# A change to a kernel

A Trainium2 kernel in raw Bass. Each change is traced through the code before it is run; then its result is given, and at the end why.

## The inputs

From the reference program:

~~~python
D_MODEL = 1024
BATCH = 1
SEQ = 1024
DEPTH = 2
N_MEM = 256
EPS = 1e-6
MLA_HEADS = 8
MLA_NOPE = 64
MLA_ROPE = 32
MLA_V = 64
MLA_Q_RANK = 256
MLA_KV_RANK = 128
ROPE_THETA = 10000.0
Q_BLOCK = 128
SSM_HEADS = 4
SSM_HEADDIM = 64
SSM_INNER = SSM_HEADS * SSM_HEADDIM
SSM_GROUPS = 2
SSM_STATE = 64
SSM_CONV = 4
SSM_CHUNK = 128
SSM_XBC = SSM_INNER + 2 * SSM_GROUPS * SSM_STATE
LRU_WIDTH = 256
LRU_BLOCKS = 4
LRU_BLOCK = LRU_WIDTH // LRU_BLOCKS
LRU_CONV = 4
LRU_C = 8.0
MEM_HEADS = 4
MEM_HEAD_DIM = D_MODEL // MEM_HEADS
D_FF = 4 * D_MODEL
MLA_OUT = MLA_HEADS * MLA_V
MIX_WIDTH = MLA_OUT + SSM_INNER + LRU_WIDTH
IN_SPLITS = (
    MLA_Q_RANK,
    MLA_KV_RANK,
    MLA_ROPE,
    SSM_INNER,
    SSM_INNER,
    SSM_GROUPS * SSM_STATE,
    SSM_GROUPS * SSM_STATE,
    SSM_HEADS,
    LRU_WIDTH,
    LRU_WIDTH,
)
D_IN_PROJ = sum(IN_SPLITS)
kernel_name = "hymba_mla_ssd_rglru_trunk"
~~~

The reference program's inputs, by name, type and shape:

~~~text
x: float32 [1, 1024, 1024]
mem: float32 [1, 256, 1024]
positions: int32 [1, 1024]
mix_norm_g: float32 [2, 1024]
w_in: float32 [2, 1024, 1700]
mla_q_norm_g: float32 [2, 256]
mla_kv_norm_g: float32 [2, 128]
mla_w_uq: float32 [2, 256, 768]
mla_w_ukv: float32 [2, 128, 1024]
mla_out_g: float32 [2, 512]
ssm_conv_w: float32 [2, 4, 512]
ssm_conv_b: float32 [2, 512]
ssm_dt_bias: float32 [2, 4]
ssm_a_log: float32 [2, 4]
ssm_d: float32 [2, 4]
ssm_norm_g: float32 [2, 256]
lru_conv_w: float32 [2, 4, 256]
lru_conv_b: float32 [2, 256]
lru_w_a: float32 [2, 4, 64, 64]
lru_b_a: float32 [2, 4, 64]
lru_w_i: float32 [2, 4, 64, 64]
lru_b_i: float32 [2, 4, 64]
lru_lambda: float32 [2, 256]
lru_out_g: float32 [2, 256]
w_out: float32 [2, 1024, 1024]
xattn_norm_g: float32 [2, 1024]
mem_norm_g: float32 [2, 1024]
w_mq: float32 [2, 1024, 1024]
w_mk: float32 [2, 1024, 1024]
w_mv: float32 [2, 1024, 1024]
w_mo: float32 [2, 1024, 1024]
mlp_norm_g: float32 [2, 1024]
w_mlp1: float32 [2, 1024, 4096]
w_mlp2: float32 [2, 4096, 1024]
final_norm_g: float32 [1024]
~~~

## The kernel

This version passes the check below. Parts that the changes do not touch are left out, as marked.

~~~python
from contextlib import ExitStack
import numpy as np
import concourse.bass as bass
from concourse import mybir
F32 = mybir.dt.float32
F32R = mybir.dt.float32r
I32 = mybir.dt.int32
BF16 = mybir.dt.bfloat16
ALU = mybir.AluOpType
ACT = mybir.ActivationFunctionType
AX = mybir.AxisListType
P = 128
DEPTH = 2
T = 1024
HT = 512
NBLK = T // P
D = 1024
DC = D // P
# ... lines 19 to 63 left out
def side_tasks():
    out = []
    for c in range(PAIRS):
# ... lines 67 to 75 left out
        for step, kind, i in plan:
            if kind == "RB" and i < 0:
                continue
# ... lines 79 to 82 left out
SIDE_NO = {(kind, i): n for n, (_, kind, i) in enumerate(SIDE)}
SHORT_BANKS = {0: 7, 1: 1, 2: 3, 3: 7, 4: 1, 5: 3}
SIDE_BANK = [SHORT_BANKS.get(step % (2 * NBLK), 7) if step < UNITS else 7 for step, _, _ in SIDE]
def last_in(bank, end):
    return max((no for no in range(end) if SIDE_BANK[no] == bank), default=None)
def sides_before(step):
    return sum(at < step for at, _, _ in SIDE)
# ... lines 90 to 92 left out
def act_reads(no):
    return sum(kind in BY_ACT for _, kind, _ in SIDE[:no + 1])
def dve_reads(no):
    return sum(kind in BY_DVE for _, kind, _ in SIDE[:no + 1])
# ... lines 97 to 123 left out
        self.eng, self.sem, self.n = eng, sem, 0
# ... lines 125 to 135 left out
def trunk(nc, xT, memT, posb, ropec, small, final_g, wt, wv, wh, lruw, outT):
    ctx = ExitStack()
    base = 16512
    K = 1024
    def at(name, offset, shape, dt=F32):
        return nc.alloc_sbuf_tensor_at(name, shape, dt, offset=base + offset, align_bytes=4)
    def sem(name):
        return ctx.enter_context(nc.semaphore(name))
    with ctx:
        A, B, RAW = 32 * K, 96 * K, 160 * K
# ... lines 146 to 148 left out
        CST = G2 + 8256
        x = at("x", 0, [P, DC, T])
        hA = at("hA", A, [P, 2, DC, T], F32R)
        hB = at("hB", B, [P, 2, DC, T], F32R)
        hT = at("hT", A, [P, 4, 2, 4, HT], F32R)
        hTf = at("hTf", A, [P, 4, 2, 4, HT])
        mu = [at(f"mu{j}", B + (4 * j + 2) * K, [P, HT]) for j in range(2)]
        qT = [[at(f"qT{c}{h}", A + (8 * c + 4 * h) * K, [P, T]) for h in range(2)] for c in range(2)]
        kT = [[at(f"kT{c}{h}", A + (16 + 8 * c + 4 * h) * K, [P, T]) for h in range(2)] for c in range(2)]
        y_mla = at("y_mla", A + 32 * K, [P, 4, T])
        v_tok = at("v_tok", A + 48 * K, [P, NBLK, HEADS * DV])
# ... lines 160 to 174 left out
        xv = at("xv", B + 40 * K, [P, 2, D])
        memg = at("memg", B + 48 * K, [P, 2, DC, NMEM], F32R)
        hAf = at("hAf", A, [P, 2, DC, T])
        xpT = [at("xpT", B + 48 * K, [P, 8, HT])[:, :, :], hAf[:, 1, :, HT:T]]
        mixed = hB[:, :, :, :].rearrange("p a k t -> p (a k) t")
        raw_early = at("raw_early", A, [P, 2, TILE])
        w_early = at("w_early", A + 16 * K, [P, 2, TILE], F32R)
# ... lines 182 to 220 left out
        ones = at("ones", o + 256, [P, 1])
# ... lines 222 to 233 left out
        ps = ctx.enter_context(nc.psum_tensor("ps", [P, 8, HT], F32))
# ... lines 235 to 243 left out
        fin_g = at("fin_g", CST + 1728, [P, DC])
        rc = at("rc", CST + 1760, [P, 3])
        att_h = at("att_h", o + 824, [P, NBLK, SH], F32R)
        cst_r = sem("constants_r")
        ld_p, cst, red_done, tab_done, pst = (
            sem(n) for n in ("ld_positions", "constants", "angles", "rope_table", "table_stored"))
        ld_x = [sem(f"ld_x{i}") for i in range(5)]
        X_GROUPS = ((0, 1), (1, 2), (2, 4), (4, 6), (6, 8))
# ... lines 252 to 257 stand in the diff
        ld_small, ld_wv, ld_lru, ld_rope, ld_mem = (
            sem(n) for n in ("ld_small", "ld_wv", "ld_lru", "ld_rope", "ld_mem"))
        ld_wh = [sem(f"ld_wh{i}") for i in range(2)]
        raw_ready = [sem(f"raw_ready{i}") for i in range(2)]
        raw_free = [sem(f"raw_free{i}") for i in range(2)]
        w_ready = [sem(f"w_ready{i}") for i in range(2)]
        t_ready = [sem(f"t_ready{i}") for i in range(2)]
        t_free = [sem(f"t_free{i}") for i in range(2)]
# ... lines 266 to 297 left out
        SCALE = 1.0 / float(np.sqrt(DQ))
# ... lines 299 to 306 left out
        def last_unit2(n):
            return n % 8, n // 8, 4 + n % 4
        def cols_of(half):
            return slice(half * HT, (half + 1) * HT)
# ... lines 311 to 315 left out
        with nc.Block() as block:
            @block.gpsimd
            def _(pool):
                pool.memset(ones[:, :], 1.0)
# ... lines 320 to 337 left out
                pool.tensor_copy(ones_r[:, :], ones[:, :]).then_inc(cst_r, 1)
                pool.tensor_copy(tri_gt_r[:, :], tri_gt[:, :]).then_inc(cst_r, 1)
            @block.scalar
            def _(act):
                act.wait_ge(cst, 2)
                act.wait_ge(cst_r, 2)
                act.activation(root[:, 0:1], ones[:, :], ACT.Copy)
            @block.tensor
            def _(pe):
# ... lines 347 to 349 left out
            def _(dve):
                dve.wait_ge(cst, 2)
                dve.wait_ge(cst_r, 2)
            for layer in range(DEPTH):
                first_layer, last_layer = layer == 0, layer == DEPTH - 1
                @block.sync
                def _(sp):
# ... lines 357 to 363 left out
                    if first_layer:
# ... lines 365 to 370 left out
                        for half in range(2):
                            rows, tokens = slice(half * NOPE, (half + 1) * NOPE), cols_of(half)
# ... lines 373 to 400 left out
                    for c in range(1, PAIRS):
# ... lines 402 to 404 left out
                        elif c == 2:
# ... lines 406 to 437 left out
                        sp.wait_ge(blk_free[i], here(blk_free[i], 2))
                        load_second(0, 1, j, i)
                    with sp.Fori(1, NFB) as b:
                        for h in range(2):
                            load_first(b, h, b * 4 + (2 * h - 1))
                            for j, i in enumerate(W2_BLK):
                                sp.wait_ge(blk_free[i], here(blk_free[i], b * 4 + 2 * h))
# ... lines 445 to 453 stand in the diff
                def _(pool):
                    if not first_layer:
                        pool.wait_ge(blk_free[1], here(blk_free[1], 0))
                    for s in range(2):
                        pool.sem_inc(raw_free[s], 1)
                    def split(r, s, used, n):
                        pool.wait_ge(raw_ready[s], here(raw_ready[s], r * 16 + 16))
                        pool.wait_ge(used, here(used, n))
                        pool.tensor_tensor(wsp[:, s, 0, :], raw[:, s, :], ones[:, 0:1].to_broadcast([P, TILE]),
# ... lines 463 to 483 left out
                    def ssd_inputs(h):
                        if h:
                            pool.wait_ge(side_ps, here(side_ps, SIDE_NO["EA", h - 1] + 1))
                        for part, a in enumerate((att_h, att_l)):
                            pool.tensor_tensor(aU[part][:, :, :], tri_le[:, :].unsqueeze(1).to_broadcast([P, SH, P]),
                                               a[:, h, :].bitcast(F32).unsqueeze(2).to_broadcast([P, SH, P]), ALU.mult)\
# ... lines 490 to 498 left out
                    def rope_add(head):
# ... lines 500 to 507 left out
                        pool.tensor_tensor(q[NOPE:DQ, :], q[NOPE:DQ, :], turned[NOPE:DQ, :], ALU.add).then_inc(q_rope, 1)
# ... lines 509 to 513 left out
                    def y_square(hf):
# ... lines 515 to 522 left out
                        pool.tensor_tensor(acc[:, cols], acc[:, cols], ysq[:, :], ALU.add).then_inc(y_acc, 1)
                    def split_early(s, dst):
                        pool.wait_ge(raw_ready[s], here(raw_ready[s], R_OUT * 16 + 16))
                        pool.tensor_tensor(dst[:, 0, :], raw_early[:, s, :], ones[:, 0:1].to_broadcast([P, TILE]),
# ... lines 527 to 587 left out
                    def split_op(i, slot, fill):
                        pool.tensor_tensor(ring[:, slot, 0, :], blk(i), ones[:, 0:1].to_broadcast([P, HT]),
# ... lines 590 to 606 left out
                    with pool.Fori(1, NFP) as f:
# ... lines 608 to 623 left out
                        sums(1, 2, 2, 3, ALU.add)
# ... lines 625 to 635 left out
                        pool.wait_ge(p_done, here(p_done, f * 7 - 4))
                        split_op(1, 2, f * 3 - 1)
                        pool.sem_inc(blk_free[1], 1)
                        for j, (done, fill) in enumerate(((5, f * 3), (6, f * 3), (7, f * 3), (4, f * 2))):
                            pool.wait_ge(blk_ready[W2_BLK[j]], here(blk_ready[W2_BLK[j]], f * 32 + 16))
                            pool.wait_ge(p_done, here(p_done, f * 7 - 7 + done))
                            split_op(W2_BLK[j], j, fill)
                            pool.sem_inc(blk_free[W2_BLK[j]], 1)
# ... lines 644 to 655 stand in the diff
                        w_hi = wsp[:, s, 0, :].rearrange("p (k m) -> p k m", m=width)
                        w_lo = wsp[:, s, 1, :].rearrange("p (k m) -> p k m", m=width)
                        n = min(cols, HT)
                        last = None
                        for at_k, k in list(enumerate(order or range(nk)))[part_of or slice(None)]:
                            if hooks:
                                hooks(at_k)
                            for w, part in ((w_hi, 0), (w_hi, 1), (w_lo, 0)):
# ... lines 664 to 678 left out
                    def means(i, src, bank):
                        pe.wait_ge(sum_ready, here(sum_ready, i + 1))
                        for half in range(2):
                            last = pe.matmul(ps[:, bank + half, :], ones[:, 0:1].to_broadcast([P, P]), src[:, cols_of(half)],
# ... lines 683 to 704 left out
                    def part_of_first(s, w_part, a, ready):
                        for k in range(DC):
# ... lines 707 to 709 left out
                            for half in range(2):
                                last = pe.matmul(ps[:, 2 * s + half, :], w, hA[:, a, k, cols_of(half)],
# ... lines 712 to 762 left out
                    for n in range(6):
                        if n < 2:
                            project_k(0, n, 4 + n).then_inc(ip_ps, 1)
                            continue
                        if n == 2:
                            pe.wait_ge(sp_v, here(sp_v, 3))
                        elif n == 4:
# ... lines 770 to 785 left out
                    def side(kind, i):
# ... lines 787 to 797 left out
                        elif kind == "K":
                            project_k(i // 2, i % 2, bank).then_inc(side_ps, 1)
                        elif kind == "EL":
                            pe.wait_ge(m_aU, here(m_aU, 2 * i + 2))
                            of_terms(tri_gt_r[:, :])
                        elif kind == "EA":
                            of_terms(ones_r[:, 0:1].to_broadcast([P, P]))
                        elif kind == "CB":
# ... lines 806 to 808 left out
                        elif kind == "TR":
# ... lines 810 to 812 left out
                        elif kind == "Y":
# ... lines 814 to 828 left out
                        else:
                            pe.wait_ge(r_inv, here(r_inv, i + 1))
                            for b in range(4):
                                for hh in range(2):
                                    last = pe.matmul(ps[hh * DV:(hh + 1) * DV, bank, b * P:(b + 1) * P],
                                                     rinv[:, hh, b:b + 1].to_broadcast([P, DV]),
# ... lines 835 to 873 left out
                    def qk_ready(n):
# ... lines 875 to 879 left out
                        elif n == 1:
                            pe.wait_ge(q_rope, here(q_rope, 2))
                        elif n % (2 * NBLK) == 0:
# ... lines 883 to 912 left out
                    for j, (src, bank) in enumerate(((sq, 4), (ss, 6), (acc, 0))):
# ... lines 914 to 918 left out
                        elif j == 2:
                            pe.wait_ge(s_exp, here(s_exp, UNITS))
                            pe.wait_ge(y_acc, here(y_acc, 2 * PAIRS))
                        for half in range(2):
                            last = pe.matmul(ps[:, bank + half, :], ones[:, 0:1].to_broadcast([P, P]), src[:, cols_of(half)],
# ... lines 924 to 954 left out
                    pe.matmul(ps[:, 6, 0:NMEM], ones[:, 0:1].to_broadcast([P, P]), rs[:, 0:NMEM],
# ... lines 956 to 1006 left out
                    for n, (kind, c) in enumerate(X_TILES):
                        if n == 1:
                            means(N_XA, ss, 6)
                        elif n == 2:
                            pe.wait_ge(mg_lo, here(mg_lo, 1))
                        elif n == 3:
# ... lines 1013 to 1038 left out
                    def xoutput(k):
# ... lines 1040 to 1042 left out
                        elif k >= DC + 2 or 2 <= k < DC:
# ... lines 1044 to 1068 left out
                    for s in range(2):
                        pe.wait_ge(w_ready[s], here(w_ready[s], R_MLP * 2 + 2))
                        pe.wait_ge(t_free[s], here(t_free[s], U_MLP + 1))
                        if s == 0:
# ... lines 1073 to 1075 left out
                            continue
                        w = wsp[:, s, :, :].rearrange("p a (k m) -> p a k m", m=P)
                        for half in range(2):
                            for k in range(DC):
                                for part, a in ((0, 0), (0, 1), (1, 0)):
                                    last = pe.matmul(ps[:, 2 + half, :], w[:, part, k, :], hB[:, a, k, cols_of(half)],
# ... lines 1082 to 1090 left out
                    def plain(rows, half):
                        return lambda a, k: hB[:, a, 4 * rows + k, cols_of(half)]
                    def summed(j):
                        return lambda a, k: hT[:, j, a, k, :]
                    def second_unit(n, place=unit2):
                        m, half, bank = place(n)
                        w = ring[:, m // 2, :, :].rearrange("p a (k m) -> p a k m", m=2 * P)
                        for k in range(2):
                            for part, h in ((0, hmh), (0, hml), (1, hmh)):
                                last = pe.matmul(ps[:, bank, :], w[:, part, k, (m % 2) * P:(m % 2 + 1) * P],
                                                 h[k][:, cols_of(half)],
# ... lines 1102 to 1132 left out
                    def pair_units(f):
                        for n in range(16):
# ... lines 1135 to 1137 left out
                            if n in (0, 2, 8):
                                pe.wait_ge(op_ready[unit2(n)[0] // 2], here(op_ready[unit2(n)[0] // 2], f * 6 + 2))
                            elif n == 10:
                                pe.wait_ge(op_ready[3], here(op_ready[3], f * 4 + 2))
                            second_unit(n)
                    with pe.Fori(1, NFP - 1 if last_layer else NFP) as f:
                        pair_products(f)
                        pair_units(f)
# ... lines 1146 to 1158 stand in the diff
                    for n in range(16):
                        if n in (0, 8):
                            pe.wait_ge(hm_lo, here(hm_lo, f * 4 + 2 + n // 4))
                        pe.wait_ge(x_add, here(x_add, f * 16 + (n - 3)))
                        if n in (0, 2, 4):
                            pe.wait_ge(op_ready[n // 2], here(op_ready[n // 2], f * 6 + 2))
# ... lines 1165 to 1171 stand in the diff
                def _(act):
                    link = Chain(act, cha)
                    link.restart()
                    def softplus_a(i, v, e, l):
                        act.wait_ge(sp_v, here(sp_v, 2 * i + 1))
                        link(act.activation(e, v, ACT.Abs))
                        link(act.activation(e, e, ACT.Exp, scale=-1.0))
                        act.activation(l, e, ACT.Ln, bias=ones[:, 0:1]).then_inc(sp_a, 1)
                    def log_mean(out, sums, width):
                        return act.activation(out, sums, ACT.Ln, bias=epsc[:, 0:1], scale=1.0 / width)
                    def rstd(out, sums, width):
                        link(log_mean(sums, sums, width))
                        return act.activation(out, sums, ACT.Exp, scale=-0.5)
                    def rstd_of(i, width, bank, out=None):
                        act.wait_ge(mean_ps, here(mean_ps, i + 1))
                        return rstd(banks(bank) if out is None else out, banks(bank), width)
                    act.wait_ge(ld_small, here(ld_small, 16))
                    if first_layer:
                        act.wait_ge(raw_ready[0], 16)
                        act.activation(wsp[:, 0, 0, :], raw[:, 0, :], ACT.Copy).then_inc(w_ready[0], 1)
                    else:
                        act.wait_ge(p_done, here(p_done, -1))
                    for k in range(DC):
# ... lines 1195 to 1198 left out
                        act.activation(hA[:, 0, k, :], x[:, k, :], ACT.Copy, scale=g("mix_g", k)).then_inc(h_hi, 1)
                    for k in range(DC):
                        if k >= 2:
                            act.wait_ge(sq_used, here(sq_used, k - 1))
                        elif k == 0 and not first_layer:
                            act.wait_ge(u_done, here(u_done, 0))
                        act.activation((sq, rs)[k % 2][:, :], x[:, k, :], ACT.Square).then_inc(sq_ready, 1)
                    link(act.activation(aneg[:, :], g("a_log", 0, SH), ACT.Exp))
                    softplus_a(0, spt[:, 0, :], spt[:, 1, :], c8[:, 0, :])
                    rstd_of(N_MIX, D, 6, rs[:, :]).then_inc(bc_done, 1)
# ... lines 1209 to 1214 left out
                    for bank in (4, 6):
                        act.activation(banks(bank), banks(bank), ACT.Exp, scale=-0.5).then_inc(norm_done, 1)
# ... lines 1217 to 1219 left out
                    def lru_act(ch):
# ... lines 1221 to 1227 left out
                        link(act.activation(lr[:, 2, :], lr[:, 0, :], ACT.Exp, scale=c8[:, 1, ch:ch + 1]))
                        act.activation(lr[:, 0, :], lr[:, 0, :], ACT.Tanh, scale=c8[:, 0, ch:ch + 1]).then_inc(lru_a, 1)
# ... lines 1230 to 1245 left out
                    def keep_k(c, half, bank, done):
                        cols = slice(half * HT, (half + 1) * HT)
                        for hh in range(2):
                            ins = act.activation(kT[c % 2][hh][0:NOPE, cols], ps[hh * NOPE:(hh + 1) * NOPE, bank, :], ACT.Copy)
                            if hh or done is ip_a:
                                ins.then_inc(done, 1)
                    def keep_q(head, half, bank, done):
                        cols = slice(half * HT, (half + 1) * HT)
                        act.activation(qT[(head // 2) % 2][head % 2][0:NOPE, cols], ps[0:NOPE, bank, :], ACT.Copy,
                                       scale=SCALE).then_inc(done, 1)
                    for n in range(6):
# ... lines 1257 to 1261 left out
                        if n == 1:
                            act.wait_ge(k_rot, here(k_rot, 1))
                            for hh in range(2):
                                act.activation(kT[0][hh][NOPE:DQ, :], ss[NOPE:DQ, :], ACT.Copy).then_inc(k_rope, 1)
                    smooth(3)
                    for b in range(NBLK):
                        act.wait_ge(v_ps, here(v_ps, b + 1))
                        act.activation(v_tok[:, b, :], ps[:, V_BANK[b], :], ACT.Copy).then_inc(v_done, 1)
                    def probs(n):
# ... lines 1271 to 1274 left out
                        act.activation(prob[:, n % 2, 0:w], banks(2 * (n % 2))[:, 0:w], ACT.Exp,
                                       bias=stat(nmx, n), accum_out=stat(esum, n)).then_inc(s_exp, 1)
                    def side_act(kind, i):
# ... lines 1278 to 1282 left out
                        elif kind == "K":
                            keep_k(i // 2, i % 2, bank, side_a)
                        elif kind == "EL":
# ... lines 1286 to 1288 left out
                            act.activation(EL[:, :, :].rearrange("p h t -> p (h t)"), ps[:, bank, :], ACT.Exp).then_inc(side_a, 1)
                        elif kind == "EA":
                            if i:
                                act.wait_ge(m_st, here(m_st, i))
                            act.activation(EA[:, :, :].rearrange("p h t -> p (h t)"), ps[:, bank, :], ACT.Exp).then_inc(side_a, 1)
                        else:
                            if i:
                                act.wait_ge(y_done, here(y_done, i))
                            act.activation(rbs[:, :], ps[:, bank, :], ACT.Copy).then_inc(side_a, 1)
                    def keep_probs_T(n):
# ... lines 1299 to 1301 left out
                        for part, j0 in enumerate(range(0, i + 1, 4)):
# ... lines 1303 to 1305 left out
                            act.activation(probT[hh][:, j0:j0 + w, (i % 2) * P:(i % 2 + 1) * P],
                                           ps[:, 4 + m % 2, 0:w * P].rearrange("p (j t) -> p j t", t=P),
                                           ACT.Copy).then_inc(pt_sb, 1)
# ... lines 1309 to 1327 left out
                    def mix_scale(j):
                        act.activation(logs[j], logs[j], ACT.Exp, scale=-0.5).then_inc(mix_rstd, 1)
                    def mix_high(n, src):
                        act.wait_ge(mix_n, here(mix_n, n + 1))
                        act.activation(mixed[:, MIX_SLOT[0][MIX_ORDER[2 + n]], :], src, ACT.Copy).then_inc(mix_hi, 1)
# ... lines 1333 to 1340 left out
                    def residual_act(i, u, hdst, gain, done):
                        for s in range(2):
                            m = i * 2 + s
                            act.wait_ge(t_free[s], here(t_free[s], i + u + 2))
                            act.activation(hdst[:, 0, m, :],
                                           x[:, m, :], ACT.Copy,
                                           scale=g(gain, m)).then_inc(h_hi, 1)
# ... lines 1348 to 1350 left out
                    for i in range(DC // 2):
# ... lines 1352 to 1357 left out
                        elif i == 1:
                            act.wait_ge(mem_col, here(mem_col, 1))
                            rstd(ps[:, 6, 0:NMEM], ps[:, 6, 0:NMEM], D).then_inc(mem_rstd, 1)
                    act.wait_ge(mg_v, here(mg_v, 1))
                    act.activation(memg[:, 0, :, :], mem_s[:, :, :], ACT.Copy).then_inc(mg_hi, 1)
                    def high(n):
# ... lines 1364 to 1366 left out
                        act.activation(wsp[:, s, 0, :], raw[:, s, :], ACT.Copy).then_inc(w_ready[s], 1)
                    rstd_of(N_XA, D, 6, rs[:, :]).then_inc(bc_done, 1)
                    high(2)
                    high(3)
                    for n, (kind, c) in enumerate(X_TILES):
                        if 2 <= n < len(X_TILES) - 2:
                            high(n + 2)
                        if kind == "k":
                            act.wait_ge(x_done, here(x_done, n + 1))
                            act.activation(xk[:, c, :], ps[:, 4 + c % 2, 0:NMEM], ACT.Copy).then_inc(xk_done, 1)
                        elif kind == "v" and c % 4 == 3:
                            act.wait_ge(x_done, here(x_done, n + 1))
                            act.activation(xv[:, :, (c // 4) * HT:(c // 4 + 1) * HT], ps[:, 6:8, :], ACT.Copy)\
                                .then_inc(mv_done, 1)
                    def xexp(i):
                        act.wait_ge(xs_max, here(xs_max, i + 1))
                        for hd in range(XH):
                            ins = act.activation(xprob[:, i % 2, hd, :],
                                                 ps[:, 2 * (i % 2) + hd // 2, (hd % 2) * NMEM:(hd % 2 + 1) * NMEM],
                                                 ACT.Exp, bias=nmx[:, i % 2, hd:hd + 1], scale=XSCALE,
                                                 accum_out=rsum[:, i % 2, hd:hd + 1])
                        ins.then_inc(xs_exp, 1)
                    def xout_hi(k):
                        n, c = k // DC, k % DC
                        act.wait_ge(xo_ps, here(xo_ps, k + 1))
                        act.activation(hA[:, 0, c, n * HT:(n + 1) * HT], ps[:, 6 + k % 2 if k < DC else 4 + k % 4, :],
                                       ACT.Copy).then_inc(xo_hi, 1)
                    xexp(0)
                    xexp(1)
                    for i in range(NBLK):
                        act.wait_ge(xpt_ps, here(xpt_ps, i + 1))
                        act.activation(xpT[i // 4][:, :, (i % 4) * P:(i % 4 + 1) * P], banks(4).rearrange("p (c t) -> p c t", t=P),
                                       ACT.Copy).then_inc(xpt_sb, 1)
# ... lines 1400 to 1408 left out
                    for k in range(4):
                        act.activation(hTf[:, 0, 1, k, :], x[:, k, HT:T], ACT.Copy, scale=g("mlp_g", k)).then_inc(ty, 1)
                    def high_sums(k, part=slice(0, 4)):
                        for n, j in list(enumerate((2, 0, 1, 3)))[part]:
                            act.wait_ge(tv, here(tv, 4 * k + n + 1))
                            act.activation(hT[:, j, 0, k, :], hTf[:, j, 1, k, :], ACT.Copy).then_inc(thi, 1)
                    high_sums(0)
                    rstd_of(N_MLP, D, 4, rs[:, :]).then_inc(bc_done, 1)
                    high_sums(1)
                    high_sums(2, slice(0, 2))
                    def hidden_hi(n, bank, k, half):
# ... lines 1420 to 1423 left out
                        act.activation(hmh[k][:, cols_of(half)], t, ACT.Copy).then_inc(hm_hi, 1)
# ... lines 1425 to 1427 left out
                    hidden_hi(4, 3, 1, 1)
                    high_sums(3)
                    with act.Fori(1, NFP) as f:
                        act.wait_ge(p_done, here(p_done, f * 7 - 6))
                        act.activation(mu[0][:, :], ps[:, 0, :], ACT.Copy).then_inc(p1_kept, 1)
                        act.wait_ge(u_done, here(u_done, f * 16))
                        for n, (bank, k, half) in enumerate(((1, 0, 0), (2, 1, 0), (3, 1, 1), (1, 0, 1))):
                            hidden_hi(f * 4 + (n + 1), bank, k, half)
# ... lines 1436 to 1450 stand in the diff
                    link.restart()
                    def first_credits():
                        for s in range(2):
                            dve.sem_inc(t_free[s], 1)
                    def softplus_v(i, out, v, e, l):
                        dve.wait_ge(sp_a, here(sp_a, i + 1))
                        n = out.shape[-1]
                        at_t = lr[:, 2, :]
                        u, w = (at_t[:, 128:128 + n], at_t[:, 192:192 + n])
                        link(dve.tensor_scalar(u, e, 1.0, None, ALU.add))
                        link(dve.tensor_scalar(w, u, -1.0, None, ALU.add))
# ... lines 1462 to 1464 left out
                        link(dve.tensor_tensor(w, w, l, ALU.add))
                        link(dve.scalar_tensor_tensor(out, v, 0.0, w, ALU.max, ALU.add))
# ... lines 1467 to 1477 left out
                    dve.tensor_tensor(ss[:, :], sq[:, :], rs[:, :], ALU.add).then_inc(sq_used, 2)
                    for k in range(2, DC):
                        dve.wait_ge(sq_used, here(sq_used, k))
                        dve.wait_ge(sq_ready, here(sq_ready, k + 1))
                        dve.tensor_tensor(ss[:, :], ss[:, :], (sq, rs)[k % 2][:, :], ALU.add).then_inc(sq_used, 1)
# ... lines 1483 to 1486 left out
                    if first_layer:
# ... lines 1488 to 1490 left out
                        link(dve.tensor_scalar(turn[:, :], ang[:, :], float(1 / (2 * np.pi)), rc[:, 1:2], ALU.mult, ALU.add))
                        link(dve.tensor_scalar(turn[:, :], turn[:, :], 12582912.0, None, ALU.add))
                        link(dve.tensor_scalar(turn[:, :], turn[:, :], -12582912.0, None, ALU.add))
                        link(dve.scalar_tensor_tensor(red[:, :], turn[:, :], -TWO_PI[0], ang[:, :], ALU.mult, ALU.add))
                        link(dve.scalar_tensor_tensor(red[:, :], turn[:, :], -TWO_PI[1], red[:, :], ALU.mult, ALU.add))
                        link(dve.scalar_tensor_tensor(red[:, :], turn[:, :], -TWO_PI[2], red[:, :], ALU.mult, ALU.add))
                        link(dve.tensor_scalar(red[:, :], red[:, :], rc[:, 2:3], None, ALU.add))
# ... lines 1498 to 1507 left out
                    def conv(t, out, w, b):
                        take(t, stage[:, 3:3 + T])
                        link(dve.tensor_scalar(out, stage[:, 3:3 + T], w[3], b, ALU.mult, ALU.add))
                        for k in (2, 1, 0):
                            ins = dve.scalar_tensor_tensor(out, stage[:, k:k + T], w[k], out, ALU.mult, ALU.add)
# ... lines 1513 to 1520 left out
                    link(dve.tensor_tensor(sq[:, :], sq[:, :], lr[:, 0, :], ALU.add))
# ... lines 1522 to 1538 left out
                    link(dve.tensor_tensor(ss[NOPE:DQ, :], ss[NOPE:DQ, :], q_tmp[NOPE:DQ, :], ALU.add))
# ... lines 1540 to 1552 left out
                    def lru_dve(ch):
# ... lines 1554 to 1556 left out
                        link(dve.scalar_tensor_tensor(d_, d_, 1.0, r_, ALU.add, ALU.mult))
# ... lines 1558 to 1561 left out
                        link(dve.tensor_tensor_scan(d_, a_, i_, 0.0, ALU.mult, ALU.add))
# ... lines 1563 to 1571 left out
                    link(dve.tensor_tensor(sq[:, :], sq[:, :], lr[:, 3, :], ALU.add))
# ... lines 1573 to 1580 left out
                    link(dve.tensor_tensor(v3, ps[:, 6, 0:256].rearrange("p (b c) -> p b c", c=32)[:, :, 0:SH],
                                           g("dt_b", 0, SH).unsqueeze(1).to_broadcast([P, NBLK, SH]), ALU.add))
# ... lines 1583 to 1585 left out
                    link(dve.tensor_tensor(att[:, :, :], dtt[:, :, :],
                                           aneg[:, :].unsqueeze(1).to_broadcast([P, NBLK, SH]), ALU.mult))
# ... lines 1588 to 1617 left out
                    def side_dve(kind, h):
                        no = SIDE_NO[kind, h]
                        bank = SIDE_BANK[no]
                        if kind == "CB":
                            dve.wait_ge(side_a, here(side_a, act_reads(SIDE_NO["EA", h])))
                            dve.wait_ge(m_cz, here(m_cz, 2 * h + 3))
                            dve.tensor_tensor(ce[:, :, :, :], cz[:, :, :].unsqueeze(2).to_broadcast([P, SG, 2, P]),
# ... lines 1625 to 1628 left out
                        elif kind == "CB":
                            dve.tensor_tensor(cbm[:, :, :], ps[:, bank, 0:2 * P].rearrange("p (g t) -> p g t", g=SG),
                                              tri_le[:, :].unsqueeze(1).to_broadcast([P, SG, P]), ALU.mult).then_inc(side_v, 1)
                            dve.wait_ge(side_v, here(side_v, dve_reads(no)))
                            dve.tensor_tensor(sw[:, :, :, :], cbm[:, :, :].unsqueeze(2).to_broadcast([P, SG, 2, P]),
                                              EL[:, :, :].rearrange("p (g a) t -> p g a t", g=SG), ALU.mult).then_inc(m_sw, 1)
                        elif kind == "TR":
                            link(dve.tensor_tensor(xd[:, :, :], ps[:, bank, 0:2 * P].rearrange("p (h d) -> p h d", h=SH),
                                                   dtt[:, h, :].unsqueeze(2).to_broadcast([P, SH, SP_]), ALU.mult))
                            dve.tensor_copy(bt[:, :], ps[:, bank, 2 * P:3 * P]).then_inc(side_v, 1)
                            dve.tensor_tensor(xdd[:, :, :], xd[:, :, :], EL[:, :, P - 1:P].to_broadcast([P, SH, SP_]),
                                              ALU.mult).then_inc(m_xd, 1)
                        else:
                            for gr in range(SG):
                                rows = slice(gr * SN, (gr + 1) * SN)
                                for hh in range(2):
                                    dve.scalar_tensor_tensor(state[rows, hh, :], state[rows, hh, :],
                                                             EA[rows, 2 * gr + hh, P - 1:P],
                                                             ps[rows, bank, 2 * P + hh * SP_:2 * P + (hh + 1) * SP_],
                                                             ALU.mult, ALU.add)
                            for gr in range(SG):
                                cols = slice(h * P, (h + 1) * P)
                                ins = dve.scalar_tensor_tensor(xs_s[:, gr, cols], xs_s[:, gr, cols], g("d_skip", gr),
                                                               ps[:, bank, gr * P:(gr + 1) * P], ALU.mult, ALU.add)
# ... lines 1653 to 1684 left out
                    dve.tensor_tensor(acc[:, HT:T], acc[:, HT:T], ysq[:, :], ALU.add).then_inc(y_acc, 1)
# ... lines 1686 to 1707 left out
                    def residual(i, u, hdst, gain, done):
                        for s in range(2):
# ... lines 1710 to 1712 left out
                            dve.tensor_tensor(xm, banks(2 * s), xm, ALU.add).then_inc(t_free[s], 1)
# ... lines 1714 to 1719 left out
                            dve.tensor_tensor(ss[:, :], ss[:, :], sq[:, :], ALU.add).then_inc(sq_used, 1)
                            dve.wait_ge(sq_used, here(sq_used, m + done + 1))
                    link(dve.memset(ss[:, :], 0.0))
                    for i in range(DC // 2):
                        residual(i, U_OUT, hA, "xattn_g", DC)
                        if i == 0:
                            dve.wait_ge(mem_sq, here(mem_sq, 2))
                            link(dve.tensor_tensor(rs[:, :], rs[:, :], banks(4), ALU.add))
                            link(dve.tensor_tensor(rs[:, 0:HT], rs[:, 0:HT], rs[:, HT:T], ALU.add))
                            dve.tensor_tensor(rs[:, 0:NMEM], rs[:, 0:NMEM], rs[:, NMEM:HT], ALU.add).then_inc(mem_sum, 1)
                        elif i == 1:
# ... lines 1731 to 1754 left out
                    def xnorm(i):
                        dve.wait_ge(xs_exp, here(xs_exp, i + 1))
                        link(dve.reciprocal(rinv[:, i % 2, :], rsum[:, i % 2, :]))
                        dve.tensor_tensor(xprob[:, i % 2, :, :], xprob[:, i % 2, :, :],
                                          rinv[:, i % 2, :].unsqueeze(2).to_broadcast([P, XH, NMEM]), ALU.mult)                            .then_inc(xp_n, 1)
# ... lines 1760 to 1778 left out
                    def sum_of(k, n):
                        t1, t2, t3, t4 = (hTf[:, j, 1, k, :] for j in range(4))
                        a, b, c, t, op = ((k + 4, 1, t1, t3, ALU.subtract), (k, 0, t1, t1, ALU.subtract),
                                          (k + 4, 1, t1, t2, ALU.add), (k + 4, 0, t2, t4, ALU.subtract))[n]
                        if n == 0:
                            dve.wait_ge(ty, here(ty, k + 1))
                        elif n >= 2:
# ... lines 1786 to 1792 left out
                    def hidden(bank, half):
                        t = ps[:, bank, :]
                        dve.scalar_tensor_tensor(t, t, 0.0, rs[:, cols_of(half)], ALU.max, ALU.mult).then_inc(hm_t, 1)
                    def hidden_lo(n, bank, k, half):
                        dve.wait_ge(hm_hi, here(hm_hi, n))
                        dve.tensor_tensor(hml[k][:, cols_of(half)], ps[:, bank, :], hmh[k][:, cols_of(half)].bitcast(F32),
                                          ALU.subtract).then_inc(hm_lo, 1)
                    def accumulate(n, units, place=unit2):
                        m, half, bank = place(n)
                        dve.wait_ge(u_done, here(u_done, units))
                        xm = x[:, m, cols_of(half)]
                        dve.tensor_tensor(xm, ps[:, bank, :], xm, ALU.add).then_inc(x_add, 1)
# ... lines 1805 to 1817 left out
                    for n in range(16):
# ... lines 1819 to 1821 left out
                        elif 9 <= n < 13:
# ... lines 1823 to 1826 left out
                    def pair_combines(f):
# ... lines 1828 to 1835 left out
                        combine(ps[:, 1, :], mu[0], 1, ALU.add)
# ... lines 1837 to 1840 left out
                        combine(mu[0][:, :], mu[0], 3, ALU.add)
                        products(5)
                        combined(2)
                        combine(mu[1][:, :], mu[0], 0, ALU.add)
                        combined(3)
                        combine(ps[:, 2, :], mu[1], 2, ALU.add)
# ... lines 1847 to 1855 left out
                        combine(ps[:, 1, :], mu[0], 1, ALU.add)
# ... lines 1857 to 1867 left out
                    if not last_layer:
                        accumulate(0, f * 16 + 1)
                        hidden_lo(f * 4 + 4, 1, 0, 1)
                        first_credits()
                        dve.wait_ge(ld_small, here(ld_small, 16, layer + 1))
                        for n in range(1, 16):
                            accumulate(n, f * 16 + (n + 1))
                            if n in (9, 11, 13):
                                mix_lows(layer + 1, [(n - 9) // 2])
                        mix_lows(layer + 1, range(3, DC))
# ... lines 1878 to 1899 stand in the diff
    L, k, m = w.shape
    t = w.reshape(L, k // rows, rows // P, P, m // cols, cols).transpose(0, 1, 4, 3, 2, 5)
    return t.reshape(L, -1, P, TILE)
def kernel(**inputs):
    import numpy as _np
    import concourse.bacc as _bacc
    from concourse import mybir as _mybir
    from concourse.bass_utils import run_bass_kernel_spmd as _run
# ... lines 1908 to 1958 left out
    small = _np.concatenate([parts[n] for n, _ in _SMALL], axis=2)
# ... lines 1960 to 1971 left out
    return _np.ascontiguousarray(got.transpose(2, 1, 0).reshape(1, T, D))
~~~

## The check

Each version is built for the chip and then run in the instruction-level simulator with its race detector on. The run must end, and the outputs must be finite and agree with the reference within bounds. A version can fail by a data race, a semaphore race, a deadlock, NaN or inf, wrong values, a read of memory that it has not written, or a refusal by the build. The simulator fills memory that was never written with NaN and refuses most reads of bytes that still belong to an earlier tile. The race detector takes semaphore waits and drains, with what follows from them, as order. Queue order serves between TensorE's matmuls and transposes, except in the row-tile case below; on another engine it does not order a compute instruction's write after an earlier compute instruction's read, whatever the distance. It also counts as data races, when nothing orders them, two engines on one PSUM bank and 32-partition quadrant, reads included; two matmuls from different row tiles of one tiling mode into one bank and quadrant; and two Pool instructions in which different Q7 cores both read or both write the same 16 partitions, the cores being counted from each operand's start partition. A wait on an engine's compute instruction covers its earlier compute instructions. Most reads of SBUF or PSUM bytes last written under another tensor's name are refused, padding included.

## Change 1, to the kernel above

~~~diff
--- before.py
+++ after.py
@@ -252,6 +252,10 @@
         x_group = (0, 1, 2, 2, 3, 3, 4, 4)
         fsq = at("fsq", A, [P, 2, DC, HT])
         fsum = at("fsum", A + 32 * K, [P, 2, HT])
+        fpart = at("fpart", A + 36 * K, [P, HT])
+        fin_r = at("fin_r", A + 38 * K, [P, HT])
+        xg = at("xg", A + 42 * K, [P, 2, HT])
+        fin_addv, fin_xg, fin_copy, fin_outp = (sem(n) for n in ("fin_addv", "fin_xg", "fin_copy", "fin_outp"))
         fin_ld, fin_sq, fin_add, fin_col, fin_rstd, fin_out, fin_st = (
             sem(n) for n in ("fin_ld", "fin_sq", "fin_add", "fin_col", "fin_rstd", "fin_out", "fin_st"))
         mem_sq, mem_sum, mem_col, mem_rstd = (sem(n) for n in ("mem_sq", "mem_sum", "mem_col", "mem_rstd"))
@@ -445,9 +449,11 @@
                                 load_second(b, h, j, i)
                     if last_layer:
                         sp.dma_start(fin_g[:, :], final_g).then_inc(fin_ld, 16)
-                        for n in range(16):
-                            sp.wait_ge(fin_out, n + 1)
-                            m, half, _ = last_unit2(n)
+                        scaled = {0: 0, 1: 0}
+                        for half, m in [(0, m) for m in range(DC)] + [(1, m) for m in (2, 3, 0, 4, 5, 6, 1, 7)]:
+                            by_pool = half and m < 2
+                            scaled[by_pool] += 1
+                            sp.wait_ge(fin_outp if by_pool else fin_out, scaled[by_pool])
                             sp.dma_start(outT[:, m, cols_of(half)], x[:, m, cols_of(half)]).then_inc(fin_st, 16)
                         sp.wait_ge(fin_st, 16 * 16)
                 @block.gpsimd
@@ -644,12 +650,16 @@
                     if last_layer:
                         n = 0
                         for half in range(2):
-                            for m in range(1, DC - half):
+                            for m in range(1, 5):
                                 pool.wait_ge(fin_sq, 8 * half + m + 1)
                                 n += 1
                                 pool.tensor_tensor(fsum[:, half, :], fsq[:, half, 0, :] if m == 1 else fsum[:, half, :],
                                                    fsq[:, half, m, :], ALU.add).then_inc(fin_add, 1)
                                 pool.wait_ge(fin_add, n)
+                        pool.wait_ge(fin_xg, 2)
+                        pool.wait_ge(fin_copy, 1)
+                        for m in range(2):
+                            pool.tensor_tensor(x[:, m, HT:T], xg[:, m, :], fin_r[:, :], ALU.mult).then_inc(fin_outp, 1)
                 @block.tensor
                 def _(pe):
                     def tile3(s, buf, rhs, nk=DC, col=0, width=TILE // DC, cols=T, hooks=None, order=None, part_of=None):
@@ -1146,13 +1156,16 @@
                     if not last_layer:
                         return
                     def fin_means(half):
-                        pe.wait_ge(fin_add, DC - 1 if not half else 2 * DC - 3)
-                        last = pe.matmul(ps[:, half, :], ones[:, 0:1].to_broadcast([P, P]), fsum[:, half, :],
-                                         start=True, stop=not half)
-                        if half:
-                            pe.wait_ge(fin_sq, 2 * DC)
-                            last = pe.matmul(ps[:, half, :], ones[:, 0:1].to_broadcast([P, P]), fsq[:, half, DC - 1, :],
-                                             start=False, stop=True)
+                        if not half:
+                            pe.wait_ge(fin_addv, 3)
+                            last = pe.matmul(ps[:, 0, :], ones[:, 0:1].to_broadcast([P, P]), fpart[:, :], start=True, stop=True)
+                        else:
+                            pe.wait_ge(fin_add, 8)
+                            pe.matmul(ps[:, 1, :], ones[:, 0:1].to_broadcast([P, P]), fsum[:, 1, :], start=True, stop=False)
+                            for m in range(5, DC):
+                                pe.wait_ge(fin_sq, DC + m + 1)
+                                last = pe.matmul(ps[:, 1, :], ones[:, 0:1].to_broadcast([P, P]), fsq[:, 1, m, :],
+                                                 start=False, stop=m == DC - 1)
                         last.then_inc(fin_col, 1)
                     f = NFP - 1
                     pair_products(f)
@@ -1165,7 +1178,7 @@
                         elif n == 6:
                             pe.wait_ge(op_ready[3], here(op_ready[3], f * 4 + 2))
                         second_unit(n, last_unit2)
-                        if n == 12:
+                        if n == 10:
                             fin_means(0)
                     fin_means(1)
                 @block.scalar
@@ -1436,15 +1449,20 @@
                     if last_layer:
                         def fin_roots(half):
                             act.wait_ge(fin_col, half + 1)
-                            rstd(ps[:, half, :], ps[:, half, :], D).then_inc(fin_rstd, 1)
+                            rstd(ps[:, 2 * half, :], ps[:, half, :], D).then_inc(fin_rstd, 1)
                         act.wait_ge(p_done, here(p_done, 7 * NFP - 7))
+                        act.wait_ge(fin_ld, 16)
                         for n in range(16):
                             m, half, _ = last_unit2(n)
                             act.wait_ge(x_add, here(x_add, 16 * NFP - 15 + n))
                             act.activation(fsq[:, half, m, :], x[:, m, cols_of(half)], ACT.Square).then_inc(fin_sq, 1)
-                            if n == 12:
+                            if 8 <= n < 10:
+                                act.activation(xg[:, m, :], x[:, m, cols_of(half)], ACT.Copy,
+                                               scale=fin_g[:, m:m + 1]).then_inc(fin_xg, 1)
+                            if n == 10:
                                 fin_roots(0)
                         fin_roots(1)
+                        act.activation(fin_r[:, :], ps[:, 1, :], ACT.Exp, scale=-0.5).then_inc(fin_copy, 1)
                 @block.vector
                 def _(dve):
                     link = Chain(dve, chv)
@@ -1878,22 +1896,27 @@
                         return
                     def scale(half, m):
                         out = x[:, m, cols_of(half)]
-                        dve.scalar_tensor_tensor(out, out, fin_g[:, m:m + 1], ps[:, half, :], ALU.mult, ALU.mult)\
+                        dve.scalar_tensor_tensor(out, out, fin_g[:, m:m + 1], ps[:, 2 * half, :], ALU.mult, ALU.mult)\
                             .then_inc(fin_out, 1)
                     dve.wait_ge(fin_ld, 16)
                     for n in range(16):
                         accumulate(n, f * 16 + (n + 1), last_unit2)
                         if n == 0:
                             hidden_lo(f * 4 + 4, 1, 0, 1)
-                    dve.wait_ge(fin_rstd, 1)
-                    for m in range(4):
-                        scale(0, m)
-                    for m in range(4, 7):
-                        scale(0, m)
-                    scale(0, 7)
-                    dve.wait_ge(fin_rstd, 2)
-                    for m in range(DC):
-                        scale(1, m)
+                        elif 7 <= n < 10:
+                            dve.wait_ge(fin_sq, 7 if n == 7 else 8)
+                            if n == 7:
+                                dve.tensor_tensor(fpart[:, :], fsq[:, 0, 5, :], fsq[:, 0, 6, :], ALU.add).then_inc(fin_addv, 1)
+                                continue
+                            dve.wait_ge(fin_addv, n - 7)
+                            if n == 9:
+                                dve.wait_ge(fin_add, 4)
+                            dve.tensor_tensor(fpart[:, :], fpart[:, :], fsq[:, 0, 7, :] if n == 8 else fsum[:, 0, :], ALU.add)\
+                                .then_inc(fin_addv, 1)
+                    for half in range(2):
+                        dve.wait_ge(fin_rstd, half + 1)
+                        for m in range(2 * half, DC):
+                            scale(half, m)
 def _columns(v):
     return v.reshape(v.shape[0], -1, P).transpose(0, 2, 1)
 def _tiles(w, rows=D, cols=P):
~~~

### Trace

1. The diff, in order.
 - Buffers: `fpart` (A+36K, 2K), `fin_r` (A+38K, 2K), `xg` (A+42K, 4K), and semaphores `fin_addv`, `fin_xg`, `fin_copy`, `fin_outp`.
 - SP: stores run in a new order and wait on `fin_out` or `fin_outp`.
 - Pool: the sum runs over m 1..4 per half, then two products write `x[:, m, HT:T]`.
 - PE: `fin_means(0)` reads `fpart` into bank 0 and moves from n==12 to n==10. `fin_means(1)` sums `fsum` and three `fsq` slices in bank 1.
 - ACT: waits `fin_ld`, writes `xg` at n 8 and 9, runs `fin_roots(0)` at n==10, sends the root of half 1 to bank 2, and adds an Exp from bank 1 into `fin_r`.
 - DVE: three `fpart` adds at n 7, 8, 9; `scale` reads bank `2 * half`; half 1 starts at m=2.

2. Do the new buffers overlap one another? `fsq` is 2·8·512·4 = 32768 bytes, so it ends at A+32K. `fsum` takes 4K, up to A+36K; `fpart` ends at A+38K, `fin_r` at A+40K, and `xg` spans A+42K to A+46K. They are disjoint. All lie within `hT` (64K from A), so there is no growth in space.

3. Who still uses those `hT` bytes? In slices of 2K, `fpart` is index 18 (j=2, a=0, k=2), `fin_r` is 19, and `xg` is 21 and 22. PE reads them in the products. ACT waits `act.wait_ge(p_done, here(p_done, 7 * NFP - 7))`. The Pool lines use `f * 7 - 7 + done` with done up to 7, so at f = NFP-1 this value is the last product. The ACT writes of `xg` and `fin_r` therefore follow every `hT` read by PE. DVE writes `fpart` after `fin_sq` 7, which ACT raised behind that same wait. The earlier ACT and DVE uses of the slices prepared those operands; their full ordering lines are partly left out, but the products consumed the results.

4. Is half 0 summed completely? Pool runs m=1 (wait `fin_sq` 2, fsq0+fsq1) up to m=4 (wait 5), with `fin_add` reaching 4. DVE at n=7 waits `fin_sq` 7 and adds slices 5 and 6, which n=5 and 6 wrote. At n=8 it waits `fin_sq` 8 and `fin_addv` 1, then adds slice 7. At n=9 it waits `fin_addv` 2 and `fin_add` 4, then adds `fsum[:, 0, :]`. All eight slices enter once. The `fpart` read after write, which the DRAIN does not protect by the Trainium skill's page on VectorE, has its own `dve.wait_ge(fin_addv, n - 7)`.

5. Half 1: Pool's local n continues 5..8 with `fin_sq` waits 10..13, giving m 0..4 in `fsum[:, 1, :]`. PE waits `fin_add` 8, then `fin_sq` 14, 15, 16 for m 5, 6, 7. `start` is true only on the first matmul, and `stop` falls on m=7. Bank 1 takes no other matmul in between. The sum is complete, and `fin_col` becomes 2.

6. Can the earlier mean deadlock? PE after unit 10 waits `fin_addv` 3. DVE needs unit 9 done (already issued and not behind this wait), `fin_sq` 8 and `fin_add` 4. ACT needs `x_add` through n=7 for `fin_sq` 8: 16·NFP-15+7, raised by `accumulate(7)`, ahead of DVE's wait at n=8. Pool needs `fin_sq` 5 only. ACT blocks in `fin_roots(0)` after the n=10 square, which needs `accumulate(10)`; DVE reaches that with unit 10 finished. At n==10 ACT depends on PE's mean, and that mean depends only on ACT's first eight squares. No cycle.

7. Does ACT's new `fin_ld` wait close one? SP issues the `fin_g` load after its block loads. Those wait on `blk_free`, raised by Pool after `p_done` counts. ACT has already waited for the last `p_done`, so PE's products need nothing further from ACT. DVE waits the same semaphore before `accumulate(0)`. Pool's last splits wait on `p_done` and block loads in the printed lines, none on this ACT section. The load can finish.

8. Bank 0: PE writes it at n==10. Earlier readers are ACT's copy to `mu[0]` and the DVE combines. PE's wait for `fin_addv` 3 follows DVE's whole earlier stream, and DVE had waited `fin_sq` 8, which covers ACT's copy. ACT then works in place on bank 0 after `fin_col` 1, and DVE reads after `fin_rstd` 1. No access of bank 0 remains unordered.

9. Bank 1 is read by DVE in `hidden_lo(f * 4 + 4, 1, 0, 1)` at n=0. PE overwrites it after `fin_add` 8, hence `fin_sq` 13, hence a later `x_add`; ordered. PE's units of half 1 use banks 4..7.

10. What does the third Exp read? `rstd` runs `link(log_mean(sums, sums, width))`, then Exp from `sums` to `out`. With sums = bank 1 and out = bank 2, bank 1 keeps the logarithm. The added Exp with scale -0.5 thus gives the same rstd, not a second exponential. The link, as used throughout, orders the log before both reads. While DVE reads bank 2 for scaling, ACT reads bank 1: different banks, no collision.

11. Bank 2 was used by hidden products and by `combine(ps[:, 2, :], ...)`. ACT writes it after `x_add` 16·NFP, which DVE raises after all those reads, and DVE's `u_done` waits cover PE's older writes, since matmuls complete in program order. That is closed too.

12. Pool's product: `xg` m=0, 1 comes from n=8, 9, where `last_unit2` gives half 1 and m 0, 1, after their `x_add`. ACT's `scale=fin_g[:, m:m + 1]` is a legal [P,1] operand, loaded by then. Pool waits `fin_xg` 2 and `fin_copy` 1, then multiplies SBUF by SBUF; no PSUM operand. It overwrites `x[:, m, HT:T]`, last read by ACT before `fin_copy` and written by DVE before `x_add`. DVE's half 1 scaling covers m 2..7 only. All Pool operands start at partition 0, so each core keeps to its own partitions.

13. SP counts: half 0 uses `fin_out` 1..8. Then m=2, 3 use 9, 10; m=0 uses `fin_outp` 1; m=4, 5, 6 use 11, 12, 13; m=1 uses `fin_outp` 2; m=7 uses 14. DVE emits 8 + 6 = 14 in that m order, and Pool emits 2 in order 0, 1. The key `by_pool` is 0, False or True, which index the dictionary as 0 and 1. Sixteen stores match the final wait on 256.

14. Four semaphores are added against the 256 on the core, of which some are reserved. The total is partly left out; the printed names do not suggest the ceiling, but it cannot be counted.

15. Weighing: sums, counts, banks and orders all agree, and no fault was met. The riskiest new access is Pool's overwrite of `x[:, m, HT:T]` beside ACT's reads; `pool.wait_ge(fin_xg, 2)` with `pool.wait_ge(fin_copy, 1)` closes it. The forecast is a pass, with residual doubt over the semaphore total and the hidden lines.

Verdict before the run: it passes the check (chance of passing: 88 in 100).

### Result

The version passed the check.

## Why change 1 passed

A near version failed with a data race:

~~~text
PsumBankConflict: PSUM bank conflict (core 0): Activation READ(ps) and the earlier DVE READ(ps) both use PSUM bank 1, partitions 0-31, and nothing orders them: the earlier instruction is DVE instruction #1949 and engine Activation is only synchronized with DVE instructions through #1935.
[cut]
~~~

From that version to this one:

~~~diff
--- before.py
+++ after.py
@@ -1450,5 +1450,5 @@
                         def fin_roots(half):
                             act.wait_ge(fin_col, half + 1)
-                            rstd(ps[:, half, :], ps[:, half, :], D).then_inc(fin_rstd, 1)
+                            rstd(ps[:, 2 * half, :], ps[:, half, :], D).then_inc(fin_rstd, 1)
                         act.wait_ge(p_done, here(p_done, 7 * NFP - 7))
                         act.wait_ge(fin_ld, 16)
@@ -1463,6 +1463,5 @@
                                 fin_roots(0)
                         fin_roots(1)
-                        act.wait_ge(fin_rstd, 2)
-                        act.activation(fin_r[:, :], ps[:, 1, :], ACT.Copy).then_inc(fin_copy, 1)
+                        act.activation(fin_r[:, :], ps[:, 1, :], ACT.Exp, scale=-0.5).then_inc(fin_copy, 1)
                 @block.vector
                 def _(dve):
@@ -1898,5 +1897,5 @@
                     def scale(half, m):
                         out = x[:, m, cols_of(half)]
-                        dve.scalar_tensor_tensor(out, out, fin_g[:, m:m + 1], ps[:, half, :], ALU.mult, ALU.mult)\
+                        dve.scalar_tensor_tensor(out, out, fin_g[:, m:m + 1], ps[:, 2 * half, :], ALU.mult, ALU.mult)\
                             .then_inc(fin_out, 1)
                     dve.wait_ge(fin_ld, 16)
~~~

The tail most easily breaks in PSUM bank 1. After `fin_roots(1)`, ACT must read that bank again to fill `fin_r` for Pool, while `fin_rstd` 2 has already released DVE to scale half 1. Neither engine waits for the other there.

The near version put the half 1 root in bank 1. DVE's `scale` read it as `ps[:, half, :]`, while ACT ran `act.activation(fin_r[:, :], ps[:, 1, :], ACT.Copy)` after `act.wait_ge(fin_rstd, 2)`. The message names an Activation read and a DVE read of bank 1. ACT was synchronized with DVE only through #1935, and the DVE read was #1949, likely one of the half 1 `scale` instructions.

The rule is in the check and on the PSUM page of the Trainium skill: two engines on one bank and quadrant conflict, reads included.

In the passing version, `rstd(ps[:, 2 * half, :], ps[:, half, :], D)` writes the half 1 root to bank 2, where `scale` reads it through `ps[:, 2 * half, :]`. Bank 1 keeps the logarithm, so ACT's extra `ACT.Exp, scale=-0.5` gives the same root. DVE's last use of bank 1 is `hidden_lo(f * 4 + 4, 1, 0, 1)`, and ACT's wait on `fin_col` 2 follows it.

The trace in hindsight. The forecast was right. Step 10 decided it: it found that `rstd` leaves the logarithm in bank 1, that the added Exp is not a second exponential, and that DVE reads bank 2 meanwhile. Step 11 closed the older uses of bank 2. Recounting `fin_sq`, `fin_add`, `fin_addv`, `fin_out` and `fin_outp` gives the trace's numbers. 

Step 12 closed Pool's overwrite of `x[:, m, HT:T]` correctly, and step 15 ranked it as the riskiest access; the near version's run shows that the bank 1 reads were the tighter place.

Steps 3 and 7 leaned in part on left-out lines about earlier `hT` uses and SP's block loads, and step 14 left the semaphore total open. The pass settles all three for the build and simulator; no chip run is shown.

To carry over. When a second engine's copy of a PSUM result is added so that a third engine can share the work, check whether that read and the existing consumer's reads fall in one bank and quadrant with no wait between them. If the copy is recomputed from the source bank, check that this bank still holds the intermediate value.
